# A change to a kernel

A Trainium2 kernel in Tile. Each change is traced through the code before it is run; then its result is given, and at the end why.

## The inputs

From the reference program:

~~~python
D_MODEL = 1024
BATCH = 1
SEQ = 512
DEPTH = 1
MIX_WIDTH = D_MODEL
ATTN_WIDTH = D_MODEL // 2
CONV_WIDTH = MIX_WIDTH - ATTN_WIDTH
HEAD_DIM = 64
N_HEADS = ATTN_WIDTH // HEAD_DIM
ROT_DIM = HEAD_DIM // 4
ROPE_THETA = 500000.0
MOBA_BLOCK = 256
MOBA_TOP_K = 3
Q_CHUNK = 64
CONV_WIDTH_K = 31
D_FF = 4 * D_MODEL
EPS = 1e-6
IN_COLS = 3 * ATTN_WIDTH + 2 * CONV_WIDTH
kernel_name = "hybrid_moba_conformer_parallel_heads"
_drawn_inputs = setup_inputs
def setup_inputs(seed: int = 0) -> dict:
    key = jax.random.key(seed)
    ks = jax.random.split(key, 16)
    f32 = jnp.float32
    L = DEPTH
    nrm = lambda k, shape, fan: jax.random.normal(k, shape, f32) * fan ** -0.5
    return {
        "x": jax.random.normal(ks[0], (BATCH, SEQ, D_MODEL), f32),
        "g_mix_norm": 1.0 + 0.02 * jax.random.normal(ks[1], (L, D_MODEL), f32),
        "w_in": nrm(ks[2], (L, D_MODEL, IN_COLS), D_MODEL),
        "b_glu": 0.02 * jax.random.normal(ks[3], (L, 2 * CONV_WIDTH), f32),
        "w_dw": nrm(ks[4], (L, CONV_WIDTH_K, 1, CONV_WIDTH), CONV_WIDTH_K),
        "b_dw": 0.02 * jax.random.normal(ks[5], (L, CONV_WIDTH), f32),
        "g_conv_ln": 1.0 + 0.02 * jax.random.normal(ks[6], (L, CONV_WIDTH), f32),
        "b_conv_ln": 0.02 * jax.random.normal(ks[7], (L, CONV_WIDTH), f32),
        "w_out": nrm(ks[8], (L, MIX_WIDTH, D_MODEL), MIX_WIDTH),
        "g_mlp_norm": 1.0 + 0.02 * jax.random.normal(ks[9], (L, D_MODEL), f32),
        "w_mlp_in": nrm(ks[10], (L, D_MODEL, D_FF), D_MODEL),
        "w_mlp_out": nrm(ks[11], (L, D_FF, D_MODEL), D_FF),
        "g_final": 1.0 + 0.02 * jax.random.normal(ks[12], (D_MODEL,), f32),
    }
def setup_inputs(seed=0):
    import zlib
    import numpy as np
    out = dict(_drawn_inputs(seed))
    spreads = {}
    factors = {'g_mix_norm': 5.251,
     'b_glu': 17.136,
     'b_dw': 13.095,
     'g_conv_ln': 58.118,
     'b_conv_ln': 22.66,
     'g_mlp_norm': 10.697,
     'g_final': 23.416}
    for name, (base, spread) in spreads.items():
        noise = np.random.default_rng([zlib.crc32(name.encode()), seed]).standard_normal(out[name].shape)
        drawn = base * np.exp(spread * noise) if base else spread * noise
        out[name] = __import__('jax').numpy.asarray(drawn.astype(out[name].dtype))
    for name, factor in factors.items():
        out[name] = (out[name] * factor).astype(out[name].dtype)
    return out
~~~

## The kernel

This version passes the check below.

~~~python
from collections import deque
from contextlib import ExitStack
import numpy as np
import concourse.bass as bass
import concourse.tile as tile
from concourse import mybir
from concourse._compat import with_exitstack
F32 = mybir.dt.float32
FR = mybir.dt.float32r
AF = mybir.ActivationFunctionType
OP = mybir.AluOpType
AX = mybir.AxisListType
P = 128
D = 1024
S = 512
NT = S // P
KD = D // P
AW = 512
CW = 512
NH = 8
HD = 64
HALF = 8
DFF = 4096
TAPS = 31
EPS = 1e-6
MASKED = -(2.0 ** 127)
POOL_BLOCKS = (0, 2)
CHUNK = 8
LAG = 3
PSTEP = 384
PCOLS = 1664
WARM = 24
C_BG = 0
C_BDW = 8
C_GLN = 12
C_BLN = 16
C_WDW = 20
C_COS = C_WDW + 4 * TAPS
C_SIN = C_COS + NT * HALF
C_G = C_SIN + NT * HALF
C_END = C_G + KD
@with_exitstack
def hybrid_layer(ctx: ExitStack, tc: tile.TileContext, x, pack, w_in, w_out, g_mlp, w1, w2, g_fin, out):
    nc = tc.nc
    perm = ctx.enter_context(tc.tile_pool(name="perm", bufs=1))
    psum = ctx.enter_context(tc.tile_pool(name="psum", bufs=8, space=bass.MemoryType.PSUM))
    ctx.enter_context(tc.manual_schedule())
    def acc(name):
        return psum.tile([P, 512], F32, tag="ps", name=name)
    def bank(name):
        return psum.tile([P, 512], F32, tag="ps", name=name)
    def f32(ap):
        return ap.bitcast(F32)
    def stat(name):
        return perm.tile([P, 1], F32, tag="st", name=name, bufs=32)
    def colblock(w, c):
        return w[:, c * P:(c + 1) * P].rearrange("(a p) b -> p a b", p=P)
    def rowpair(w, k, c0):
        return w[k * P:(k + 2) * P, c0:c0 + 512].rearrange("(a p) b -> p a b", p=P)
    srcs = []
    for i in range(4):
        srcs += [colblock(w_in, 16 + i), colblock(w_in, 12 + i)]
    for w in range(3):
        srcs += [rowpair(w_in, k, w * AW) for k in range(0, KD, 2)]
    for k0 in (0, 4):
        for hf in range(2):
            srcs += [rowpair(w_out, k, hf * 512) for k in (k0, k0 + 2)]
    for c in range(DFF // P // CHUNK):
        srcs += [colblock(w1, c * CHUNK + b) for b in range(CHUNK)]
        for hf in range(2):
            srcs += [rowpair(w2, c * CHUNK + k, hf * 512) for k in range(0, CHUNK, 2)]
    raws, parts = {}, {}
    RAW, SPL = 4, 3
    def load_unit():
        n = len(raws)
        if n < len(srcs):
            raw = perm.tile([P, 1024], F32, tag="raw", name=f"raw{n}", bufs=RAW)
            nc.sync.dma_start(raw.rearrange("p (a b) -> p a b", a=srcs[n].shape[1]), srcs[n])
            raws[n] = raw
    def split_unit(hi_eng=None):
        n = len(parts)
        if n < len(srcs):
            hi = perm.tile([P, 1024], FR, tag="wh", name=f"wh{n}", bufs=SPL)
            lo = perm.tile([P, 1024], FR, tag="wl", name=f"wl{n}", bufs=SPL)
            if hi_eng is nc.vector:
                nc.vector.tensor_copy(hi, raws[n])
            else:
                nc.scalar.copy(hi, raws[n])
            nc.vector.tensor_sub(lo, raws[n], f32(hi))
            a = srcs[n].shape[1]
            parts[n] = (hi.rearrange("p (a b) -> p a b", a=a), lo.rearrange("p (a b) -> p a b", a=a))
            load_unit()
    def resident_unit(hi, lo):
        n = len(parts)
        raw = raws[n].rearrange("p (a b) -> p a b", a=srcs[n].shape[1])
        nc.scalar.copy(hi, raw)
        nc.vector.tensor_sub(lo, raw, f32(hi))
        parts[n] = None
        nunit[0] += 1
        load_unit()
    nunit = [0]
    def unit(ahead=2):
        n = nunit[0]
        nunit[0] += 1
        while len(parts) < min(n + 1 + ahead, len(srcs)):
            split_unit()
        return parts[n]
    bgq = {"dve": deque(), "pool": deque()}
    credit = {"dve": 0.0, "pool": 0.0}
    share = {"dve": 0.6, "pool": 0.97}
    def background(us):
        for e, q in bgq.items():
            credit[e] += us * share[e]
            while q and credit[e] >= q[0][0]:
                cost, fn = q.popleft()
                credit[e] -= cost
                fn()
            if not q:
                credit[e] = min(credit[e], 0.0)
    def mm3(ps, sh, sl, mh, ml, first, last):
        nc.tensor.matmul(ps, sh, mh, start=first, stop=False)
        nc.tensor.matmul(ps, sh, ml, start=False, stop=False)
        nc.tensor.matmul(ps, sl, mh, start=False, stop=last)
        background(3 * mh.shape[-1] / 2400)
    xt = [perm.tile([P, D], F32, tag="x", name=f"x{t}", bufs=NT) for t in range(NT)]
    pk = perm.tile([P, C_END], F32, name="pk")
    for t in range(2):
        nc.sync.dma_start(xt[t], x[t * P:(t + 1) * P, :])
    nc.sync.dma_start(pk, pack)
    load_unit()
    load_unit()
    for t in range(2, NT):
        nc.sync.dma_start(xt[t], x[t * P:(t + 1) * P, :])
    load_unit()
    load_unit()
    mhalf = perm.tile([P, 1], F32, name="mhalf")
    nc.gpsimd.memset(mhalf, -0.5)
    ident = perm.tile([P, P], F32, name="ident")
    nc.gpsimd.memset(ident, 1.0)
    nc.gpsimd.affine_select(ident, ident, pattern=[[-1, P]], base=0, channel_multiplier=1,
                            compare_op=OP.is_equal, fill=0.0)
    warm = bank("warm")
    for _ in range(WARM):
        nc.tensor.transpose(warm[:, 0:P], ident, ident)
    identr = perm.tile([P, P], FR, name="identr")
    nc.vector.tensor_copy(identr, ident)
    maskf = perm.tile([P, P], F32, name="maskf")
    nc.gpsimd.memset(maskf, 0.0)
    nc.gpsimd.affine_select(maskf, maskf, pattern=[[-1, P]], base=0, channel_multiplier=1,
                            compare_op=OP.is_ge, fill=MASKED)
    maskr = perm.tile([P, P], FR, name="maskr")
    nc.vector.tensor_copy(maskr, maskf)
    def rsqrt_of(ssq, scale, add, name):
        ms = stat(f"ms_{name}")
        nc.gpsimd.tensor_scalar(ms, ssq, scale, add, op0=OP.mult, op1=OP.add)
        r = stat(f"r_{name}")
        nc.gpsimd.tensor_tensor(r, ms, mhalf, op=OP.pow)
        return r
    phA = ExitStack()
    pa = phA.enter_context(tc.tile_pool(name="pa", bufs=1))
    xh = perm.tile([P, KD, S], FR, tag="xh", name="xh")
    xl = perm.tile([P, KD, S], FR, tag="xl", name="xl")
    def norm1(t):
        xn = pa.tile([P, D], F32, tag="ptah", name=f"xn{t}", bufs=2)
        ssq = stat(f"ssq{t}")
        nc.scalar.activation(xn, xt[t], AF.Square, accum_out=ssq)
        r = rsqrt_of(ssq, 1.0 / D, EPS, f"n1{t}")
        nc.vector.tensor_scalar(xn, xt[t], r, None, op0=OP.mult)
        return xn
    KORD = (0, 2, 4, 6, 1, 3, 5, 7)
    def transpose_half(xns, hf):
        banks = [acc(f"tx{hf}{b}") for b in range(4)]
        for s in range(2):
            for c in KORD:
                nc.tensor.transpose(banks[c // 2][:, (c % 2) * 256 + s * P:(c % 2) * 256 + (s + 1) * P],
                                    xns[s][:, c * P:(c + 1) * P], ident)
        for c in KORD:
            tp = banks[c // 2][:, (c % 2) * 256:(c % 2 + 1) * 256]
            g = pk[:, C_G + c:C_G + c + 1]
            h, l = xh[:, c, hf * 256:(hf + 1) * 256], xl[:, c, hf * 256:(hf + 1) * 256]
            nc.scalar.activation(h, tp, AF.Copy, scale=g)
            nc.vector.scalar_tensor_tensor(l, tp, g, f32(h), op0=OP.mult, op1=OP.subtract)
    def block(ps, w, mh, ml, cols=slice(0, S)):
        for n, k in enumerate(KORD):
            mm3(ps[:, cols], w[0][:, k], w[1][:, k], mh[:, k, cols], ml[:, k, cols], n == 0, n == KD - 1)
    H0, H1 = slice(0, S // 2), slice(S // 2, S)
    xns = [norm1(0), norm1(1)]
    split_unit()
    transpose_half(xns, 0)
    split_unit()
    xns = [norm1(2), norm1(3)]
    hins, accs = {}, {}
    def wtap(i, j):
        c = C_WDW + i * TAPS + j
        return pk[:, c:c + 1]
    def conv_dve(i, j):
        if j == 0:
            nc.vector.tensor_scalar(accs[i], hins[i][:, 0:S], wtap(i, 0), pk[:, C_BDW + i:C_BDW + i + 1],
                                    op0=OP.mult, op1=OP.add)
        else:
            nc.vector.scalar_tensor_tensor(accs[i], hins[i][:, j:j + S], wtap(i, j), accs[i],
                                           op0=OP.mult, op1=OP.add)
    def conv_pool(i, j):
        if j == 0:
            nc.gpsimd.tensor_scalar(accs[i], hins[i][:, 0:S], wtap(i, 0), pk[:, C_BDW + i:C_BDW + i + 1],
                                    op0=OP.mult, op1=OP.add)
        else:
            tmp = pa.tile([P, S], F32, tag="ctmp", name=f"ct{i}_{j}", bufs=3)
            nc.scalar.activation(tmp, hins[i][:, j:j + S], AF.Copy, scale=wtap(i, j))
            nc.gpsimd.tensor_tensor(accs[i], accs[i], tmp, op=OP.add)
    def glu(i, zg, za):
        sg = pa.tile([P, S], F32, tag="sg", name=f"sg{i}", bufs=1)
        nc.scalar.activation(sg, zg, AF.Sigmoid, bias=pk[:, C_BG + 4 + i:C_BG + 5 + i])
        hin = pa.tile([P, TAPS - 1 + S], F32, tag="hin", name=f"hin{i}", bufs=4)
        nc.gpsimd.memset(hin[:, 0:TAPS - 1], 0.0)
        nc.vector.scalar_tensor_tensor(hin[:, TAPS - 1:], za, pk[:, C_BG + i:C_BG + i + 1], sg,
                                       op0=OP.add, op1=OP.mult)
        hins[i] = hin
        accs[i] = pa.tile([P, S], F32, tag="acc", name=f"acc{i}", bufs=4)
        e, fn, cost = ("pool", conv_pool, 1.33) if i in POOL_BLOCKS else ("dve", conv_dve, 0.67)
        for j in range(TAPS):
            bgq[e].append((cost, lambda i=i, j=j: fn(i, j)))
    z = [bank(f"u{n}") for n in range(3)]
    w = [unit(0), unit(1)]
    block(z[0], w[0], xh, xl, H0)
    block(z[1], w[1], xh, xl, H0)
    transpose_half(xns, 1)
    w.append(unit(0))
    block(z[2], w[2], xh, xl, H0)
    for n in range(3):
        block(z[n], w[n], xh, xl, H1)
        if n == 1:
            glu(0, z[0], z[1])
            split_unit()
    for n in range(3, 8):
        zn = bank(f"u{n}")
        block(zn, unit(), xh, xl)
        z.append(zn)
        if n % 2:
            glu(n // 2, z[n - 1], z[n])
    qTh = pa.tile([P, 4, S], FR, name="qTh")
    qTl = pa.tile([P, 4, S], FR, name="qTl")
    kTh = pa.tile([P, 4, S], FR, name="kTh")
    kTl = pa.tile([P, 4, S], FR, name="kTl")
    vh = pa.tile([P, NT, AW], FR, name="vh")
    vl = pa.tile([P, NT, AW], FR, name="vl")
    def kmajor(banks, mh, ml, k, w, kk, first, last):
        for t in range(NT):
            ts = slice(t * P, (t + 1) * P)
            mm3(banks[t], mh[:, k, ts], ml[:, k, ts], w[0][:, kk], w[1][:, kk], first, last)
    def rope(nm, t, ps):
        qf = pa.tile([P, AW], F32, tag="pr", name=f"{nm}f{t}", bufs=LAG + 1)
        nc.scalar.activation(qf, ps, AF.Copy, scale=HD ** -0.5 if nm == "q" else 1.0)
        qv = qf.rearrange("p (h d) -> p h d", h=NH)
        cos = pk[:, C_COS + t * HALF:C_COS + (t + 1) * HALF].unsqueeze(1).to_broadcast([P, NH, HALF])
        sin = pk[:, C_SIN + t * HALF:C_SIN + (t + 1) * HALF].unsqueeze(1).to_broadcast([P, NH, HALF])
        rt = pa.tile([P, 4, NH, HALF], F32, tag="rope", name=f"rp{nm}{t}", bufs=1)
        x1, x2 = qv[:, :, 0:HALF], qv[:, :, HALF:2 * HALF]
        nc.vector.tensor_tensor(rt[:, 0], x1, cos, op=OP.mult)
        nc.vector.tensor_tensor(rt[:, 1], x2, sin, op=OP.mult)
        nc.vector.tensor_tensor(rt[:, 2], x2, cos, op=OP.mult)
        nc.vector.tensor_tensor(rt[:, 3], x1, sin, op=OP.mult)
        nc.vector.tensor_tensor(x1, rt[:, 0], rt[:, 1], op=OP.subtract)
        nc.vector.tensor_tensor(x2, rt[:, 2], rt[:, 3], op=OP.add)
        return qf
    def rope_transpose(nm, t, qf):
        tp = bank(f"tp{nm}{t}")
        for p in range(4):
            nc.tensor.transpose(tp[:, p * P:(p + 1) * P], qf[:, p * P:(p + 1) * P], ident)
        h, l = (qTh, qTl) if nm == "q" else (kTh, kTl)
        tv = tp.rearrange("p (a b) -> p a b", a=4)
        hs, ls = h[:, :, t * P:(t + 1) * P], l[:, :, t * P:(t + 1) * P]
        nc.scalar.copy(hs, tv)
        nc.vector.tensor_sub(ls, tv, f32(hs))
    def project(nm, late):
        banks = [acc(f"{nm}{t}") for t in range(NT)]
        for kp in range(0, KD, 2):
            w = unit()
            for kk in range(2):
                kmajor(banks, xh, xl, kp + kk, w, kk, kp + kk == 0, kp + kk == KD - 1)
                if late:
                    late.popleft()()
        return banks
    def roped(nm, banks):
        qfs = [rope(nm, t, banks[t]) for t in range(NT)]
        return deque(lambda t=t: rope_transpose(nm, t, qfs[t]) for t in range(NT))
    share["dve"] = 0.7
    qb = project("q", deque())
    share["dve"] = 0.42
    kb = project("k", roped("q", qb))
    late = roped("k", kb)
    share["dve"] = 0.2
    vb = [acc(f"v{t}") for t in range(NT)]
    for kp in range(0, KD, 2):
        w = unit(1) if kp < 2 else None
        for kk in range(2):
            k = kp + kk
            if kp < 2:
                kmajor(vb, xh, xl, k, w, kk, k == 0, False)
                late.popleft()()
                late.popleft()()
    slots = [(h, qt) for h in range(NH) for qt in range(NT)]
    scored, probs, pT, tps = {}, {}, {}, {}
    def scores(h, qt):
        p, r0 = h // 2, (h % 2) * HD
        rows = slice(r0, r0 + HD)
        n = (qt + 1) * P
        qs = slice(qt * P, (qt + 1) * P)
        sp = bank(f"s{h}{qt}")
        qh, ql = qTh[rows, p, qs], qTl[rows, p, qs]
        kh, kl = kTh[rows, p, 0:n], kTl[rows, p, 0:n]
        nc.tensor.matmul(sp[:, 0:n], qh, kh, start=True, stop=False)
        nc.tensor.matmul(sp[:, 0:n], qh, kl, start=False, stop=False)
        nc.tensor.matmul(sp[:, 0:n], ql, kh, start=False, stop=False)
        nc.tensor.matmul(sp[:, qs], identr, maskr, start=False, stop=True)
        nm = stat(f"nm{h}{qt}")
        scored[h, qt] = sp, nm
    def row_max(h, qt):
        n = (qt + 1) * P
        sp, nm = scored[h, qt]
        nc.vector.tensor_reduce(nm, sp[:, 0:n], AX.X, OP.max, negate=True)
    def exponentials(h, qt):
        n = (qt + 1) * P
        sp, nm = scored.pop((h, qt))
        pr = pa.tile([P, S], F32, tag="pr", name=f"pr{h}{qt}", bufs=LAG + 1)
        sm = stat(f"sm{h}{qt}")
        nc.scalar.activation(pr[:, 0:n], sp[:, 0:n], AF.Exp, bias=nm, accum_out=sm)
        probs[h, qt] = pr, sm
    def normalise(h, qt):
        n = (qt + 1) * P
        pr, sm = probs[h, qt]
        rs = stat(f"rs{h}{qt}")
        nc.vector.reciprocal(rs, sm)
        nc.gpsimd.tensor_scalar(pr[:, 0:n], pr[:, 0:n], rs, 1.0, op0=OP.mult, op1=OP.mult)
    def prob_transpose(h, qt):
        pr, _ = probs.pop((h, qt))
        tp = bank(f"pt{h}{qt}")
        for j in range(qt + 1):
            nc.tensor.transpose(tp[:, j * P:(j + 1) * P], pr[:, j * P:(j + 1) * P], ident)
        tps[h, qt] = tp
    def key_tiles(pt, qt):
        back = 256 if qt == 3 else 0
        c0 = qt * P - back
        v = pt[:, c0:c0 + PSTEP * (qt + 1)].rearrange("p (a b) -> p a b", b=PSTEP)
        return v[:, :, back:back + P]
    def prob_high(h, qt):
        tp = tps[h, qt]
        if qt == 0:
            pT[h] = [pa.tile([P, PCOLS], FR, tag="ptah", name=f"ph{h}", bufs=2),
                     pa.tile([P, PCOLS], FR, tag="ptal", name=f"pl{h}", bufs=2)]
        nc.scalar.copy(key_tiles(pT[h][0], qt), tp[:, 0:(qt + 1) * P].rearrange("p (a b) -> p a b", b=P))
    def prob_low(h, qt):
        ph, pl = pT[h]
        tv = tps.pop((h, qt))[:, 0:(qt + 1) * P].rearrange("p (a b) -> p a b", b=P)
        nc.vector.tensor_sub(key_tiles(pl, qt), tv, f32(key_tiles(ph, qt)))
    mix, outs = {}, {}
    def values(h):
        p = h // 2
        ph, pl = pT.pop(h)
        op = bank(f"o{h}")
        outs[h] = op
        cs = slice(p * P, (p + 1) * P)
        for j in range(NT):
            q0 = j * P
            seen = slice(PSTEP * j + q0, PSTEP * j + S)
            mm3(op[:, q0:], vh[:, j, cs], vl[:, j, cs], ph[:, seen], pl[:, seen], j == 0, j == NT - 1)
    def mix_high(h):
        rows = slice((h % 2) * HD, (h % 2 + 1) * HD)
        nc.scalar.copy(mix["h"][rows, h // 2], outs[h][rows])
    def mix_low(h):
        p, rows = h // 2, slice((h % 2) * HD, (h % 2 + 1) * HD)
        op = outs.pop(h)
        nc.vector.tensor_sub(mix["l"][rows, p], op[rows], f32(mix["h"][rows, p]))
    ys = {}
    cps, cbs, lnr, yT = {}, {}, {}, {}
    def ln_transpose(t):
        cps[t] = acc(f"cp{t}")
        for i in range(4):
            nc.tensor.transpose(cps[t][:, i * P:(i + 1) * P], accs[i][:, t * P:(t + 1) * P], ident)
    def ln_stats(t):
        st = perm.tile([P, 6], F32, tag="bn", name=f"bn{t}", bufs=2)
        nc.vector.bn_stats(st, cps[t])
        mv = perm.tile([P, 2], F32, tag="mv", name=f"mv{t}", bufs=2)
        nc.vector.bn_aggr(mv, st)
        lnr[t] = mv, rsqrt_of(mv[:, 1:2], 1.0, EPS, f"ln{t}")
    def ln_scale(t):
        mv, r = lnr.pop(t)
        ys[t] = pa.tile([P, CW], F32, tag="hin", name=f"y{t}", bufs=4)
        nc.vector.tensor_scalar(ys[t], cps.pop(t), mv[:, 0:1], r, op0=OP.subtract, op1=OP.mult)
    def ln_back(i):
        cbs[i] = bank(f"cb{i}")
        for t in range(NT):
            nc.tensor.transpose(cbs[i][:, t * P:(t + 1) * P], ys[t][:, i * P:(i + 1) * P], ident)
    def ln_store(i):
        yT[i] = pa.tile([P, S], F32, tag="acc", name=f"yT{i}", bufs=4)
        nc.scalar.copy(yT[i], cbs.pop(i))
    def swish(i):
        nc.scalar.activation(yT[i], yT[i], AF.Silu, bias=pk[:, C_BLN + i:C_BLN + i + 1],
                             scale=pk[:, C_GLN + i:C_GLN + i + 1])
        nc.vector.tensor_copy(mix["h"][:, 4 + i], yT[i])
        nc.vector.tensor_sub(mix["l"][:, 4 + i], yT[i], f32(mix["h"][:, 4 + i]))
    events = []
    def at(place, fn, *args):
        events.append((place, len(events), fn, args))
    U = {}
    def take(n):
        U[n] = unit(0)
    def vmm(k, t):
        w, ts = U[17 + (k - 2) // 2], slice(t * P, (t + 1) * P)
        mm3(vb[t], xh[:, k, ts], xl[:, k, ts], w[0][:, k % 2], w[1][:, k % 2], False, k == KD - 1)
    def v_store(t):
        nc.scalar.copy(vh[:, t], vb[t])
        nc.vector.tensor_sub(vl[:, t], vb[t], f32(vh[:, t]))
    def mix_tiles():
        mix["h"] = perm.tile([P, KD, S], FR, tag="xh", name="mixh")
        mix["l"] = perm.tile([P, KD, S], FR, tag="xl", name="mixl")
    y0, y1 = {}, {}
    def omm(y, t, k, w, kk):
        if t not in y:
            y[t] = acc(f"y0{t}") if y is y0 else bank(f"y1{t}")
        ts = slice(t * P, (t + 1) * P)
        mm3(y[t], mix["h"][:, k, ts], mix["l"][:, k, ts], U[w][0][:, kk], U[w][1][:, kk], k == 0, False)
    def tap(e):
        if bgq[e]:
            bgq[e].popleft()[1]()
    NS = len(slots)
    for i, s in enumerate(slots):
        at(i, scores, *s)
        at(i + 0.2, row_max, *s)
        at(i + 0.6, exponentials, *s)
        at(i + 1.25, normalise, *s)
        at(i + LAG + 0.15, prob_transpose, *s)
        at(i + LAG + 0.4, prob_high, *s)
        at(i + LAG + 0.55, prob_low, *s)
    at(0, take, 17)
    at(0.7, split_unit)
    at(0.7, take, 18)
    at(3.2, split_unit)
    at(3.2, take, 19)
    for j in range(24):
        at(0.3 + j / 3, vmm, 2 + j // 4, j % 4)
    share["dve"] = share["pool"] = 0.0
    for i in range(10):
        at(i + 0.7, tap, "dve")
        at(i + 0.3, tap, "pool")
    at(7.9, mix_tiles)
    for t in range(NT):
        at(8.1 + 0.4 * t, v_store, t)
    for n, place in ((20, 5.7), (21, 8.7), (22, 10.7), (23, 29.5)):
        at(place, split_unit)
        at(place, take, n)
    for j in range(4):
        at(9.8 + j, ln_transpose, j)
        at(10.1 + j, ln_stats, j)
        at(11 + j, ln_scale, j)
        at(14.3 + j, ln_back, j)
        at(14.8 + j, ln_store, j)
    for h in range(NH):
        p = max(10.2, 4 * h + 8.3)
        at(p, values, h)
        at(p + 0.9, mix_high, h)
        at(p + 1.1, mix_low, h)
    for k in range(3):
        for j, d in enumerate((0.4, 1.4, 2.7, 3.4)):
            at(8 * k + 14 + d, omm, y0, j, k, 20 + k // 2, k % 2)
    for t, place in enumerate((34.5, 35.5, 37, 38)):
        for k in range(3):
            at(place + 0.2 * k, omm, y1, t, k, 22 + k // 2, k % 2)
    for i in range(4):
        at(34.5 + i / 2, swish, i)
    for t in range(NT):
        at(39 + t / 4, omm, y0, t, 3, 21, 1)
        at(40 + t / 4, omm, y1, t, 3, 23, 1)
    events.sort(key=lambda e: e[:2])
    for _, _, fn, args in events:
        fn(*args)
    phA.close()
    pm = ctx.enter_context(tc.tile_pool(name="pm", bufs=1, reuse_waits="tile"))
    gml = perm.tile([P, D], F32, tag="gbc", name="gmlpbc", bufs=1)
    nc.scalar.dma_start(gml, bass.AP(tensor=g_mlp.tensor, offset=g_mlp.offset, ap=[[0, P], [1, D]]))
    c0 = {}
    def half_ssq(t, name):
        hn = pm.tile([P, D], F32, tag="ostage", name=f"{name}{t}", bufs=2)
        ssq = stat(f"ssq0{name}{t}")
        nc.scalar.activation(hn[:, 0:512], xt[t][:, 0:512], AF.Square, accum_out=ssq)
        c0[t] = stat(f"c0{name}{t}")
        nc.gpsimd.tensor_scalar(c0[t], ssq, 1.0 / D, EPS, op0=OP.mult, op1=OP.add)
    def norm(t, g, name, done=None):
        hn = pm.tile([P, D], F32, tag="ostage", name=f"{name}n{t}", bufs=2)
        ssq = stat(f"ssq1{name}{t}")
        nc.scalar.activation(hn[:, 512:], xt[t][:, 512:], AF.Square, accum_out=ssq)
        r = rsqrt_of(ssq, 1.0 / D, c0[t], f"{name}{t}")
        for hf in range(2):
            cols = slice(hf * 512, (hf + 1) * 512)
            nc.vector.scalar_tensor_tensor(hn[:, cols], xt[t][:, cols], r, g[:, cols], op0=OP.mult, op1=OP.mult)
            if done:
                done(hn, t, cols)
        return hn
    ff = {}
    def ff_tiles(c):
        ff["h"] = pm.tile([P, CHUNK, S], FR, tag="ffh", name=f"ffh{c}")
        ff["l"] = pm.tile([P, CHUNK, S], FR, tag="ffl", name=f"ffl{c}")
    hTh = pm.tile([P, KD, S], FR, name="hTh")
    hTl = pm.tile([P, KD, S], FR, name="hTl")
    ff_tiles("w")
    for n in range(0, CHUNK, 2):
        resident_unit(ff["h"][:, n:n + 2], ff["l"][:, n:n + 2])
    def transpose_tile(t, src):
        for b in range(2):
            tp = acc(f"th{t}{b}")
            for j in range(4):
                c = 4 * b + j
                nc.tensor.transpose(tp[:, j * P:(j + 1) * P], src[:, c * P:(c + 1) * P], ident)
            h = hTh[:, 4 * b:4 * b + 4, t * P:(t + 1) * P]
            l = hTl[:, 4 * b:4 * b + 4, t * P:(t + 1) * P]
            tv = tp.rearrange("p (a b) -> p a b", a=4)
            nc.scalar.copy(h, tv)
            nc.vector.tensor_sub(l, tv, f32(h))
    hns = []
    for t in range(NT):
        for hf, ps in ((0, y0[t]), (1, y1[t])):
            cols = slice(hf * 512, (hf + 1) * 512)
            for k in range(4, KD):
                j = hf * 4 + k - 4
                ts = slice(t * P, (t + 1) * P)
                mm3(ps, mix["h"][:, k, ts], mix["l"][:, k, ts], ff["h"][:, j], ff["l"][:, j], False, k == KD - 1)
                if t and hf == 1 and k == 6:
                    transpose_tile(t - 1, hns[t - 1])
            if hf == 0 and t < 3:
                split_unit()
            nc.vector.tensor_add(xt[t][:, cols], xt[t][:, cols], ps)
            if hf == 0:
                half_ssq(t, "h")
        hns.append(norm(t, gml, "h"))
    NCH = DFF // P // CHUNK
    def relu_square(c, b, ps):
        rl = pm.tile([P, S], F32, tag="rl", name=f"rl{c}_{b}", bufs=2)
        nc.scalar.activation(rl, ps, AF.Relu)
        sq = pm.tile([P, S], F32, tag="sq", name=f"sq{c}_{b}", bufs=2)
        nc.vector.tensor_mul(sq, rl, rl)
        nc.scalar.copy(ff["h"][:, b], sq)
        nc.vector.tensor_sub(ff["l"][:, b], sq, f32(ff["h"][:, b]))
    def store(ot, t, cols):
        nc.sync.dma_start(out[t * P:(t + 1) * P, cols], ot[:, cols])
    gfi = None
    for c in range(NCH):
        ff_tiles(c)
        b0 = 0
        if c == 0:
            w = [unit(0) for n in range(3)]
            z = [bank(f"ff0_{n}") for n in range(3)]
            for n in range(3):
                block(z[n], w[n], hTh, hTl, H0)
            transpose_tile(3, hns[3])
            for n in range(3):
                block(z[n], w[n], hTh, hTl, H1)
                relu_square(c, n, z[n])
                if n < 2:
                    split_unit()
            b0 = 3
            gfi = perm.tile([P, D], F32, tag="gbc", name="gfinbc", bufs=1)
            nc.scalar.dma_start(gfi, bass.AP(tensor=g_fin.tensor, offset=g_fin.offset, ap=[[0, P], [1, D]]))
        for b in range(b0, CHUNK):
            ps = bank(f"ff{c}_{b}")
            block(ps, unit(), hTh, hTl)
            relu_square(c, b, ps)
        def zmm(ps, k, t, w, first, last):
            ts = slice(t * P, (t + 1) * P)
            mm3(ps, ff["h"][:, k, ts], ff["l"][:, k, ts], w[0][:, k % 2], w[1][:, k % 2], first, last)
        for hf in range(2):
            cols = slice(hf * 512, (hf + 1) * 512)
            banks = [acc(f"z{c}{hf}{t}") for t in range(NT)]
            final = c == NCH - 1 and hf == 1
            tail = CHUNK - 4 if final else CHUNK
            for kp in range(0, tail, 2):
                w = unit()
                for k in (kp, kp + 1):
                    for t in range(NT):
                        zmm(banks[t], k, t, w, k == 0, k == CHUNK - 1)
            if not final:
                for t in range(NT):
                    nc.vector.tensor_add(xt[t][:, cols], xt[t][:, cols], banks[t])
                    if c == NCH - 1:
                        half_ssq(t, "f")
                continue
            w = [unit(0), unit(1)]
            for t in range(NT):
                for k in range(tail, CHUNK):
                    zmm(banks[t], k, t, w[(k - tail) // 2], False, k == CHUNK - 1)
                nc.vector.tensor_add(xt[t][:, cols], xt[t][:, cols], banks[t])
                norm(t, gfi, "f", store)
def _rope_tables():
    inv = np.float32(500000.0) ** (-np.arange(HALF, dtype=np.float32) * np.float32(2.0) / np.float32(2 * HALF))
    ang = np.arange(S, dtype=np.float32)[:, None] * inv.astype(np.float32)[None, :]
    return np.cos(ang).astype(np.float32), np.sin(ang).astype(np.float32)
def kernel(x, g_mix_norm, w_in, b_glu, w_dw, b_dw, g_conv_ln, b_conv_ln, w_out, g_mlp_norm, w_mlp_in,
           w_mlp_out, g_final):
    import concourse.bacc as bacc
    from concourse.bass_utils import run_bass_kernel_spmd
    def arr(a):
        return np.ascontiguousarray(np.asarray(a))
    pack = np.empty((P, C_END), np.float32)
    pack[:, C_BG:C_BG + 8] = arr(b_glu).reshape(8, P).T
    pack[:, C_BDW:C_BDW + 4] = arr(b_dw).reshape(4, P).T
    pack[:, C_GLN:C_GLN + 4] = arr(g_conv_ln).reshape(4, P).T
    pack[:, C_BLN:C_BLN + 4] = arr(b_conv_ln).reshape(4, P).T
    pack[:, C_WDW:C_COS] = arr(w_dw).reshape(TAPS, 4, P).transpose(2, 1, 0).reshape(P, 4 * TAPS)
    cos, sin = _rope_tables()
    pack[:, C_COS:C_SIN] = cos.reshape(NT, P, HALF).transpose(1, 0, 2).reshape(P, NT * HALF)
    pack[:, C_SIN:C_G] = sin.reshape(NT, P, HALF).transpose(1, 0, 2).reshape(P, NT * HALF)
    pack[:, C_G:C_END] = arr(g_mix_norm).reshape(KD, P).T
    arrays = {
        "x": arr(x).reshape(S, D),
        "pack": pack,
        "w_in": arr(w_in).reshape(D, -1),
        "w_out": arr(w_out).reshape(D, D),
        "g_mlp": arr(g_mlp_norm).reshape(1, D),
        "w1": arr(w_mlp_in).reshape(D, DFF),
        "w2": arr(w_mlp_out).reshape(DFF, D),
        "g_fin": arr(g_final).reshape(1, D),
    }
    nc = bacc.Bacc("TRN2", target_bir_lowering=False, num_devices=1)
    args = [nc.dram_tensor(n, a.shape, F32, kind="ExternalInput").ap() for n, a in arrays.items()]
    args.append(nc.dram_tensor("out", (S, D), F32, kind="ExternalOutput").ap())
    with tile.TileContext(nc) as tc:
        hybrid_layer(tc, *args)
    r = run_bass_kernel_spmd(nc, [arrays], core_ids=[0])
    return r.results[0]["out"].reshape(1, S, D)
~~~

## The check

Each version is built for the chip and then run in the instruction-level simulator with its race detector on. The run must end, and the outputs must be finite and agree with the reference within bounds. A version can fail by a data race, a semaphore race, a deadlock, NaN or inf, wrong values, a read of memory that it has not written, or a refusal by the build. The simulator fills memory that was never written with NaN and refuses most reads of bytes that still belong to an earlier tile. Tile gives a tile its slot at its first write; tiles of one tag take their slots in the order in which the code first writes them, while other ready work may be reordered; a deadlock over slots is found when the kernel is built. The race detector takes semaphore waits and drains, with what follows from them, as order. Queue order serves between TensorE's matmuls and transposes, except in the row-tile case below; on another engine it does not order a compute instruction's write after an earlier compute instruction's read, whatever the distance. It also counts as data races, when nothing orders them, two engines on one PSUM bank and 32-partition quadrant, reads included; two matmuls from different row tiles of one tiling mode into one bank and quadrant; and two Pool instructions in which different Q7 cores both read or both write the same 16 partitions, the cores being counted from each operand's start partition. A wait on an engine's compute instruction covers its earlier compute instructions. Most reads of SBUF or PSUM bytes last written under another tensor's name are refused, padding included.

## Change 1, to the kernel above

~~~diff
--- before.py
+++ after.py
@@ -446,23 +446,25 @@
     at(7.9, mix_tiles)
     for t in range(NT):
         at(8.1 + 0.4 * t, v_store, t)
-    for n, place in ((20, 5.7), (21, 8.7), (22, 10.7), (23, 29.5)):
+    for n, place in ((20, 5.7), (21, 18.7), (22, 22.7), (23, 29.5)):
         at(place, split_unit)
         at(place, take, n)
     for j in range(4):
-        at(9.8 + j, ln_transpose, j)
-        at(10.1 + j, ln_stats, j)
-        at(11 + j, ln_scale, j)
-        at(14.3 + j, ln_back, j)
-        at(14.8 + j, ln_store, j)
+        at(10.4 + 1.5 * j, ln_transpose, j)
+        at(10.7 + 1.5 * j, ln_stats, j)
+        at(11.5 + 1.5 * j, ln_scale, j)
+        at(18.3 + j, ln_back, j)
+        at(18.8 + j, ln_store, j)
     for h in range(NH):
         p = max(10.2, 4 * h + 8.3)
         at(p, values, h)
         at(p + 0.9, mix_high, h)
         at(p + 1.1, mix_low, h)
     for k in range(3):
-        for j, d in enumerate((0.4, 1.4, 2.7, 3.4)):
+        for j, d in enumerate((0.4, 1.7, 3.4)):
             at(8 * k + 14 + d, omm, y0, j, k, 20 + k // 2, k % 2)
+    for k in range(3):
+        at(33.5 + k / 2, omm, y0, 3, k, 20 + k // 2, k % 2)
     for t, place in enumerate((34.5, 35.5, 37, 38)):
         for k in range(3):
             at(place + 0.2 * k, omm, y1, t, k, 22 + k // 2, k % 2)
~~~

### Trace

1. The diff, in order.
   - Hunk line 1: the `split_unit`/`take` places of unit 21 move from 8.7 to 18.7, and of unit 22 from 10.7 to 22.7. Units 20 (5.7) and 23 (29.5) stay. Tags touched: `wh`, `wl` (`SPL` = 3) and `raw` (`RAW` = 4).
   - Hunk line 2: `ln_transpose`, `ln_stats`, `ln_scale` go to a 1.5 pitch from 10.4, 10.7, 11.5. Touches PSUM tag `ps` (`cp*`), and tags `bn`, `mv`, `st`, `hin`.
   - Hunk line 3: `ln_back`, `ln_store` go to 18.3+j and 18.8+j. Touches `ps` (`cb*`) and tag `acc`.
   - Hunk line 4: the `y0` matmuls for k = 0..2 cover three row tiles at offsets 0.4, 1.7, 3.4.
   - Hunk line 5: row tile 3 of `y0` gets k = 0, 1, 2 at 33.5, 34.0, 34.5, using `U[20]`, `U[20]`, `U[21]`.

2. Unit numbering. `srcs` holds 8 GLU units (0-7), then 12 for q, k, v (8-19). `w_out` with k0 = 0 gives 20, 21 (left half, rows k 0-1 and 2-3) and 22, 23 (right half). With k0 = 4 it gives 24-27. `20 + k // 2` therefore gives 20 for k = 0, 1 and 21 for k = 2, so the new line names the right weights.

3. Are units 21 and 22 present when first read? Unit 21 is first read at k = 2: 8*2+14+0.4 = 30.4, after 18.7. Unit 22 is first read by `omm` on `y1` at 34.5, after 22.7. `take` calls `unit(0)`, which returns `parts[n]` with `nunit` counting 20, 21, 22, 23 in event order. Splits stay in number order. Closed.

4. Slots of `wh`/`wl` for the first splits. Unit 20 at 5.7 needs one of three slots; 17, 18, 19 were the holders. Unit 17 is read by `vmm` with k = 2, 3, j = 0..7, at 0.3 to 2.63, so it is free. Unit 21 at 18.7 takes the slot of 18 (last read j = 15, at 5.3). Unit 22 at 22.7 takes the slot of 19 (last read j = 23, at 7.97). Both close with room to spare.

5. LN reads. The taps: ten each of `tap` for "dve" and "pool" end at 9.7 and 9.3, both before `ln_transpose` 0 at 10.4; formerly it stood at 9.8, so the move only adds distance. `ln_transpose` t at 10.4, 11.9, 13.4, 14.9 writes `cps[t]`; `ln_stats` at 10.7, 12.2, 13.7, 15.2 reads it; `ln_scale` at 11.5, 13, 14.5, 16 pops it. Each place follows its producer. `mv` with 2 buffers: `mv2` is written at 13.7, after `mv0` was read at 11.5. Closed.

6. `hin` and `acc` reuse. `y0` (the LN tile) takes a `hin` slot at 11.5, after every tap is issued. `ln_back` 0 at 18.3 reads `ys[0..3]`, the last written at 16. `yT[0]` takes an `acc` slot at 18.8, after the last reader of `accs`, `ln_transpose(3)` at 14.9. `swish` 0 at 34.5 reads `yT[0]`, and `ln_store(3)` is at 21.8. Closed.

7. Accumulation groups. Row tile 3 starts with k == 0 at 33.5, so `start` is true on its first matmul in a fresh bank. Then k = 1, 2 follow, k = 3 comes at 39.75, and k = 4..7 come in the later loop. Each group owns its bank, so no other group's start clears its bits. Values would be right.

8. PSUM pressure. `y0[3]` now takes its bank at 33.5 instead of 17.4, which lowers the count through the attention middle. Around 18.3 the long-lived ones are `y0[0..2]`, plus `cb0` and a few of `s*`, `pt*`, `o*`. Nothing here forces a ninth bank on its own.

9. Now the slot for unit 23. Its split stays at 29.5: `hi = perm.tile([P, 1024], FR, tag="wh", ..., bufs=SPL)`, then `nc.scalar.copy(hi, raws[n])` as first write. Which of the three held tiles is free at 29.5?
   - `wh22` and `wl22`: taken at 22.7, first read at 34.5 by `y1`. Live.
   - `wh21` and `wl21`: first read at 30.4, last at 39.75. Live.
   - `wh20` and `wl20`: before the change the k = 0 reads were at 14.4, 15.4, 16.7, 17.4 and the k = 1 reads at 22.4, 23.4, 24.7, 25.4, so the slot was free before 29.5. After it, row tiles 0-2 read unit 20 at 14.4, 15.7, 17.4 and 22.4, 23.7, 25.4, but row tile 3 reads it at 33.5 (k = 0) and 34.0 (k = 1).
   No slot is free at 29.5. This holds whichever slot the pool prefers, because all three tiles have accesses later in the code.

10. Does the wait on `wh20` close a cycle? The ScalarE copy of unit 23 needs the TensorE matmul of event 34.0 finished. The code runs under `tc.manual_schedule()`, with events sorted by place. The Trainium skill's PSUM page says the ScalarE queue is strict FIFO and matmuls start and complete in program order. After 29.5, ScalarE has `exponentials` for slot 29 at 29.6. Slot 29's `prob_transpose` is at 29+3.15 = 32.15, on TensorE, ahead of 33.5 and 34.0. It reads `pr`, written by that exponential. So:
    - copy for `wh23` waits for the matmul at 34.0;
    - that matmul is behind the transpose at 32.15;
    - that transpose waits for the exponential at 29.6, queued behind the copy.
    The cycle is closed.

11. Could the exponential be hoisted past the copy? Engine order is that of the code under the manual schedule, so it cannot. `wl23` on VectorE has the same trouble: `tensor_sub` into `wl` waits for the same release, with `row_max` of slot 30 (30.2) behind it.

12. `raw` side, for completeness. `raw23` was loaded after the split of unit 19, and needs nothing from unit 20's matmuls. The load is not the blocker. Units 24-27 come after the events and are never reached.

13. Weighing. The LN shifts, the new places of 21 and 22, and the start flags all close. The one fault is that row tile 3 of `y0` now reads `U[20]` at 33.5 and 34.0, while unit 23 must take its slot at 29.5 with only `SPL` = 3. It is certain on every schedule that keeps the code's order, and a deadlock over slots is found at the build, so no data or value fault can precede it. The forecast is a deadlock on the `wh` tag at the split of unit 23.

Verdict before the run: it deadlocks (chance of passing: 3 in 100).

### Result

The version deadlocked.

~~~text
DeadlockException: Deadlock detected!
Tile raw27_2098 (needed by I-2099, InstDMACopy from kernel.py::78) is waiting for a slot of tag 'raw' of pool 'perm' (bufs=4); all of that tag's slots are held by raw23_1301, raw24_1390, raw25_1805, raw26_1928.
Tile wh23_2094 (needed by I-2096, InstTensorCopy from kernel.py::88) is waiting for a slot of tag 'wh' of pool 'perm' (bufs=3); all of that tag's slots are held by wh20_1386, wh21_1801, wh22_1924.
Tile pt70_2133 (needed by I-2134, InstMatmult from kernel.py::339) is waiting for a slot of tag 'ps' of pool 'psum' (bufs=8); all of that tag's slots are held by pt62_2083, pt63_2110, s71_2077, s72_2104, s73_2127, y00_1672, y01_1714, y02_1767.
If the tiles on a line above must be live at the same time, raise bufs= for their tag or give some of them another tag.
  line 627, in kernel: with tile.TileContext(nc) as tc:
~~~

## Trying a fix

Step 9 found this fault and step 10 closed its cycle. `wh23_2094` is the split at 29.5; `wh20_1386` is held for row tile 3's reads at 33.5 and 34.0, beside `wh21_1801` and `wh22_1924`. `raw27_2098` and `pt70_2133` queue behind it. Unit 23 must be split after 34.0 and before its first read at 34.9.

~~~diff
--- before.py
+++ after.py
@@ -447,5 +447,5 @@
     for t in range(NT):
         at(8.1 + 0.4 * t, v_store, t)
-    for n, place in ((20, 5.7), (21, 18.7), (22, 22.7), (23, 29.5)):
+    for n, place in ((20, 5.7), (21, 18.7), (22, 22.7), (23, 34.2)):
         at(place, split_unit)
         at(place, take, n)
~~~

At 34.2 every read of `wh20` and `wl20` is already issued, and `y1` first reads unit 23 at 34.9, so the slot wait points backwards only. `raw27` is loaded in the same split, before the resident units need it. PSUM, counted in code order, peaks at eight banks at 37: four `y0`, three `y1` and `o7`, which leaves before `y1[3]` at 38. The remaining risk is a bank or ordering fault that the deadlock hid; the count makes that small. Chance of passing: 93 in 100.

The patched version passed the check.

The pass confirms that a split at 34.2 finds its slot and that no second fault was hidden; the patched version was not run on a chip. The patch cures the fault and keeps every move of change 1. It gives up the early split of unit 23. "Unit 23 must be split after 34.0" is stricter than the rule, even with row tile 3's reads left in place and `SPL` at 3. A split placed before a last read deadlocks only if that read needs something queued behind the split; otherwise the split merely waits for it. By the code, a split at 33.8 would wait only for the matmul at 34.0, which needs nothing placed after 33.8 on ScalarE or VectorE. Placing row tile 3's unit 20 reads before 29.5 is another mend. The split at 33.8 is not tested here.

## Why change 1 failed

The deciding rule is that a slot frees only after its tile's last access; the message names the holders, and the code order under `manual_schedule()` puts what the last read of `wh20` needs behind the split of unit 23. Before the change, unit 20 was last read at 25.4, ahead of the split at 29.5, so the fourth tile always found a slot of `SPL`. The patched order restores that relation: last read at 34.0, split at 34.2.

On a chip. The build stops while the instructions are being ordered, so no program exists and nothing reaches a chip.

The trace in hindsight. The forecast was right, by the real cause. Step 9 decided it, and step 10 closes a valid ring through the transpose at 32.15, but the message shows TensorE stopped earlier, at `pt70` (31.15), for lack of a bank.

Step 12 is false where it says "Units 24-27 come after the events and are never reached": each split of unit n loads raw n+4, so `raw24`, `raw25` and `raw26` were already held, and `raw27` is requested by the split of unit 23.

Step 8 left the banks at "Nothing here forces a ninth bank on its own". That holds in code order, but the `ps` line is a link of the ring: with the split stuck, the score and probability tiles behind it kept their banks, which step 8 did not follow. The first result did not test steps 5 to 7; the patched version keeps those lines, and its pass bears them out.

To carry over. When a matmul that reads a rotating weight tile is moved later in a hand-ordered schedule, compare its new place with the place where the tile `bufs` units ahead is first written, and follow what queues behind that write.
